# A change to a kernel

A Trainium2 kernel in raw Bass. Each change is traced through the code before it is run; then its result is given, and at the end why.

## The inputs

From the reference program:

~~~python
D_MODEL = 1024
BATCH = 1
SEQ = 512
DEPTH = 1
PLE_DIM = 256
SB_HEADS = 8
SB_HEAD_DIM = 64
SB_BLOCK = 128
RET_HEADS = 8
RET_QK_DIM = 64
RET_V_DIM = 128
RET_CHUNK = 128
ROPE_BASE = 10000.0
D_FF = 2816
CONV_WIDTH = 3
EPS = 1e-6
SB_W = SB_HEADS * SB_HEAD_DIM
RET_QK_W = RET_HEADS * RET_QK_DIM
RET_V_W = RET_HEADS * RET_V_DIM
IN_SPLITS = (SB_W, SB_W, SB_W, RET_QK_W, RET_QK_W, RET_V_W, RET_V_W, D_MODEL, D_MODEL)
D_IN = SB_W * 3 + RET_QK_W * 2 + RET_V_W * 2 + D_MODEL * 2
kernel_name = "hybrid_stickbreak_retention_convglu_ple"
_drawn_inputs = setup_inputs
def setup_inputs(seed: int = 0) -> dict:
    key = jax.random.key(seed)
    ks = jax.random.split(key, 20)
    def nrm(k, shape, fan_in):
        return jax.random.normal(k, shape, jnp.float32) * (fan_in ** -0.5)
    def gain(k, shape):
        return 1.0 + 0.1 * jax.random.normal(k, shape, jnp.float32)
    L = DEPTH
    return {
        "x": jax.random.normal(ks[0], (BATCH, SEQ, D_MODEL), jnp.float32),
        "p": jax.random.normal(ks[1], (DEPTH, BATCH, SEQ, PLE_DIM), jnp.float32),
        "g_mix": gain(ks[2], (L, D_MODEL)),
        "w_in": nrm(ks[3], (L, D_MODEL, D_IN), D_MODEL),
        "sb_q_gain": gain(ks[4], (L, SB_HEADS, SB_HEAD_DIM)),
        "sb_k_gain": gain(ks[5], (L, SB_HEADS, SB_HEAD_DIM)),
        "ret_norm_gain": gain(ks[6], (L, RET_HEADS, RET_V_DIM)),
        "w_branch_sb": nrm(ks[7], (L, SB_W, D_MODEL), SB_W),
        "w_branch_ret": nrm(ks[8], (L, RET_V_W, D_MODEL), RET_V_W),
        "w_out": nrm(ks[9], (L, D_MODEL, D_MODEL), D_MODEL),
        "g_ffn": gain(ks[10], (L, D_MODEL)),
        "w_up": nrm(ks[11], (L, D_MODEL, 2 * D_FF), D_MODEL),
        "conv_w": nrm(ks[12], (L, CONV_WIDTH, D_FF), CONV_WIDTH),
        "conv_b": 0.02 * jax.random.normal(ks[13], (L, D_FF), jnp.float32),
        "w_down": nrm(ks[14], (L, D_FF, D_MODEL), D_FF),
        "g_ple": gain(ks[15], (L, D_MODEL)),
        "w_ple_gate": nrm(ks[16], (L, D_MODEL, D_MODEL), D_MODEL),
        "w_ple_proj": nrm(ks[17], (L, PLE_DIM, D_MODEL), PLE_DIM),
    }
def setup_inputs(seed=0):
    import zlib
    import numpy as np
    out = dict(_drawn_inputs(seed))
    spreads = {}
    factors = {'sb_q_gain': 3.773, 'sb_k_gain': 3.613, 'conv_b': 6.035, 'g_ple': 3.797}
    for name, (base, spread) in spreads.items():
        noise = np.random.default_rng([zlib.crc32(name.encode()), seed]).standard_normal(out[name].shape)
        drawn = base * np.exp(spread * noise) if base else spread * noise
        out[name] = __import__('jax').numpy.asarray(drawn.astype(out[name].dtype))
    for name, factor in factors.items():
        out[name] = (out[name] * factor).astype(out[name].dtype)
    return out
~~~

## The kernel

This version passes the check below. Parts that the changes do not touch are left out, as marked.

~~~python
from contextlib import ExitStack
import concourse.bass as bass
from concourse import mybir
F32 = mybir.dt.float32
F32R = mybir.dt.float32r
I32 = mybir.dt.int32
ALU = mybir.AluOpType
ACT = mybir.ActivationFunctionType
P = 128
SEQ = 512
D = 1024
KD = D // P
NT = SEQ // P
PAIRS = 4
FB = 2816 // P
PB = 256 // P
EPS = 1e-6
RING = 3
SLOTS = 9
RAW_OF = {0: 0, 1: 1, 2: 2, 3: 3, 4: 4, 7: 5, 8: 6}
RAWS = 7
RAW_X = 8
# ... lines 23 to 27 left out
DOWN_K = (8, 8, 6)
PLE0 = DOWN0 + 3 * KD
PLET0 = DOWN0 + KD
T_H, T_YR, T_YS = 0, 8, 16
T_SBQ, T_SBK, T_SBV = 20, 21, 22
T_RQ, T_RK, T_RV = 23, 24, 25
T_AT = 27
T_YQ = 27
T_SQ = 31
T_X0 = 8
T_M = 20
T_G = 8
T_P = 30
N_TILES = 32
A_X = 0
A_RAW, A_SQ, A_SQY, A_SWAP, A_Y = 0, 2, 3, 4, 5
A_FAC, A_COS, A_G, A_T = 9, 10, 12, 14
A_AT, A_CP = 14, 16
A_YE, A_YX = 16, 14
A_SG = (10, 14, 8)
A_RS, A_ACC, A_CONV, A_C, A_SQR, A_U = 8, 9, 10, 12, 13, 16
A_P = 14
N_F32 = 18
H_ORDER = (0, 1, 2, 4, 3, 5, 6, 7)
C_ONES, C_BLOCK, C_IDENT, C_NEGU, C_NEG1, C_MASK = range(6)
N_CONST = 6
G_MIX, G_FFN, G_PLE, G_RET, G_SBQ, G_SBK = 0, 8, 16, 24, 32, 36
N_GAIN = 40
def build(nc, xT, pT, w_in, w_a, w_b, w_out, w_up, w_down, w_pg, w_pp, g_mix, g_ffn, g_ple, g_ret, g_sbq, g_sbk,
          conv_w, conv_b, consts, decay, rope, outT):
    with ExitStack() as ctx:
        def sb(name, shape, dt):
            return ctx.enter_context(nc.sbuf_tensor(name, shape, dt))
        def sem(name):
            return ctx.enter_context(nc.semaphore(name))
        hi = sb("hi", [P, N_TILES, SEQ], F32R)
        lo = sb("lo", [P, N_TILES, SEQ], F32R)
        fs = sb("fs", [P, N_F32, SEQ], F32)
        fs_flat = fs[:, :, :].rearrange("p t n -> p (t n)")
        w_f = [sb(f"w_f{r}", [P, 8, P], F32) for r in range(RING)]
        w_hi = [sb(f"w_hi{r}", [P, 8, P], F32R) for r in range(RING)]
        w_lo = [sb(f"w_lo{r}", [P, 8, P], F32R) for r in range(RING)]
        cst = sb("cst", [P, N_CONST, P], F32)
        ones_r = sb("ones_r", [P, P], F32R)
        mrev = sb("mrev", [P, SEQ], F32)
        block_r = sb("block_r", [P, P], F32R)
        rfac = sb("rfac", [P, 1], F32)
        gain = sb("gain", [P, N_GAIN, 1], F32)
        cw = sb("cw", [P, 4, FB, 1], F32)
        eps = sb("eps", [P, 1], F32)
        bank = [ctx.enter_context(nc.psum_tensor(f"dense{b}", [P, SEQ], F32)) for b in range(3)]
        z = ctx.enter_context(nc.psum_tensor("z", [P, 2, SEQ], F32))
        aty = ctx.enter_context(nc.psum_tensor("aty", [P, 3, SEQ], F32))
        misc, ybank = aty[:, 0, :], aty[:, 2, :]
        s_wdma = [sem(f"s_wdma{r}") for r in range(RING)]
        s_whi, s_wlo, s_used = sem("s_whi"), sem("s_wlo"), sem("s_used")
        s_cst, s_gmix, s_gain, s_eps, s_cr = sem("s_cst"), sem("s_gmix"), sem("s_gain"), sem("s_eps"), sem("s_cr")
        s_x = [sem(f"s_x{i}") for i in range(4)]
        s_xsq, s_xst, s_rope, s_dec = sem("s_xsq"), sem("s_xst"), sem("s_rope"), sem("s_dec")
        s_xhi, s_xlo, s_xacc = sem("s_xhi"), sem("s_xlo"), sem("s_xacc")
        s_xln, s_xrs, s_hf, s_hhi, s_h = sem("s_xln"), sem("s_xrs"), sem("s_hf"), sem("s_hhi"), sem("s_h")
        s_evac = sem("s_evac")
        s_raw_done = sem("s_raw_done")
        s_sq, s_stat, s_rs, s_nrm, s_nhi = sem("s_sq"), sem("s_stat"), sem("s_rs"), sem("s_nrm"), sem("s_nhi")
        s_sqhi, s_sqlo = sem("s_sqhi"), sem("s_sqlo")
# ... lines 93 to 95 left out
        s_misc = sem("s_misc")
        s_z, s_beta, s_f, s_scan, s_a = sem("s_z"), sem("s_beta"), sem("s_f"), sem("s_scan"), sem("s_a")
        s_tr, s_athi, s_atlo = sem("s_tr"), sem("s_athi"), sem("s_atlo")
# ... lines 99 to 115 left out
        def read(tile):
            return tile - (OUT0 - 17)
        def a_sq(j, t):
            return A_T + t if isinstance(j, int) else A_SQ
        def keys(i):
            return P * (i + 1)
        def group(g):
            return ((3,), (2, 0), (1,))[g]
# ... lines 124 to 138 left out
        def r_pair(t, i):
            at = T_AT + 2 * (i % 2)
            return t[:, at:at + 2, 0:width(i)]
# ... lines 142 to 147 left out
        def norm_y_pair():
            return fs[:, A_SQY:A_SQY + 5:4, :]
        block = ctx.enter_context(nc.Block())
        @block.sync
        def _(sp):
            def load(c, r, src, kt, first=False):
                if not first:
                    sp.wait_ge(s_wlo, c - 2)
                sp.dma_start(w_f[r][:, 0:kt, :], src).then_inc(s_wdma[r], 16)
            def load_x(i):
                sp.dma_start(fs[:, A_X + 2 * i:A_X + 2 * i + 2, :], xT[:, 2 * i:2 * i + 2, :]).then_inc(s_x[i], 16)
            load(0, 0, w_in[0], 8, first=True)
            for i in range(4):
                load_x(i)
            load(1, 1, w_in[1], 8, first=True)
            sp.dma_start(cst[:, :, :], consts).then_inc(s_cst, 16)
            load(2, 2, w_in[2], 8, first=True)
# ... lines 165 to 242 left out
                pool.dma_start(gain[:, col:col + n, 0], src).then_inc(s_gain, 16)
            pool.dma_start(cw[:, 0:3, :, 0], conv_w).then_inc(s_cw, 16)
            pool.dma_start(cw[:, 3, :, 0], conv_b).then_inc(s_cw, 16)
        @block.tensor
        def _(pe):
            mm = nc.tensor.matmul
            def split3(out, w1, w0, x1, x0, start, stop, skip=False):
                mm(out, w1, x1, start=start, stop=False, skip_group_check=skip)
                mm(out, w1, x0, start=False, stop=False, skip_group_check=skip)
                return mm(out, w0, x1, start=False, stop=stop, skip_group_check=skip)
            def chunk(c, r, b, kt, tile0, hooks=None, k_first=0, last=True, before=None):
                pe.wait_ge(s_wlo, c + 1)
                for k in range(kt):
                    if before and k in before:
                        pe.wait_ge(*before[k])
                    ins = split3(bank[b][:, :], w_hi[r][:, k, :], w_lo[r][:, k, :], hi[:, tile0 + k, :],
                                 lo[:, tile0 + k, :], start=(k_first + k == 0), stop=(last and k == kt - 1))
                    if k == kt - 1:
                        ins.then_inc(s_used, 1)
                    if hooks and k in hooks:
                        hooks[k]()
            def stat(w, src, done):
                return mm(misc, cst[:, w, :], fs[:, src, :], start=True, stop=True).then_inc(done, 1)
            def stat_qk(j, t, free):
                if isinstance(j, int):
                    pe.wait_ge(s_sq, t + 1)
                    pe.wait_ge(*free)
                    stat(C_BLOCK, a_sq(j, t), s_stat)
                else:
                    pe.wait_ge(s_sqlo, 2 * j + t - 1)
                    pe.wait_ge(*free)
                    mm(misc, block_r[:, :], hi[:, T_SQ, :], start=True, stop=False)
                    mm(misc, block_r[:, :], lo[:, T_SQ, :], start=False, stop=True).then_inc(s_stat, 1)
# ... lines 276 to 310 left out
            def sb_turn(j, g):
                if g == 0:
                    pe.wait_ge(s_raw_done, RAWS * j + 3)
                    if not isinstance(j, int):
                        pe.wait_ge(s_misc, 3 * j + 2)
                else:
                    pe.wait_ge(s_atlo, 3 * j + g)
# ... lines 318 to 323 left out
            def sb_values(j, hd, kb):
                if hd == 0 and kb == NT - 1:
                    pe.wait_ge(s_raw_done, RAWS * j + 3)
                    if not isinstance(j, int):
                        pe.wait_ge(s_yraw, j)
                if hd == 1 and kb == NT - 1:
                    pe.wait_ge(s_ysraw, 2 * j + 1)
# ... lines 331 to 355 left out
                                 r_pair(hi, i)[:, hd, :], r_pair(lo, i)[:, hd, :], start=(i == 0), stop=(i == NT - 1),
                                 skip=True)
                ins.then_inc(s_vr, 1)
            def free_bank(j, s):
                pe.wait_ge(s_evac, SLOTS * j + s - 2)
            def front(j, prev, first_chunk, tail=False):
                def at(f, *a):
                    return lambda: f(*a)
                places = {(0, 1): at(r_scores, prev, 0), (0, 3): at(turn_v, prev, 8, (s_raw_done, RAWS * j - 1)),
                          (0, 6): at(r_scores, prev, 1), (1, 0): at(r_values, prev, 0), (1, 3): at(r_scores, prev, 2),
                          (1, 6): at(r_values, prev, 1), (2, 0): at(r_scores, prev, 3), (2, 2): at(r_values, prev, 2),
                          (2, 5): at(r_values, prev, 3)}
                if not tail:
                    places[1, 4] = at(stat_qk, j, 0, (s_raw_done, RAWS * j))
                    places[2, 4] = at(stat_qk, j, 1, (s_misc, 3 * j))
                for s in range(3):
                    free_bank(j, s)
                    chunk(first_chunk + s, s, s, KD, T_H, {k: places[s, k] for k in range(KD) if (s, k) in places})
            def back(j, prev):
                def at(f, *a):
                    return lambda: f(*a)
                places = {(5, 2): at(sb_scores, j, 1), (5, 3): at(sb_turn, j, 0), (6, 0): at(sb_values, j, 0, 3),
                          (6, 3): at(sb_scores, j, 2), (6, 4): at(sb_turn, j, 1), (7, 0): at(sb_values, j, 0, 2),
                          (7, 2): at(sb_turn, j, 2), (7, 5): at(sb_values, j, 0, 1), (7, 6): at(sb_values, j, 0, 0),
                          (8, 0): at(sb_values, j, 1, 3), (8, 1): at(sb_values, j, 1, 2),
                          (8, 2): at(sb_values, j, 1, 1), (8, 3): at(sb_values, j, 1, 0),
                          (8, 6): at(turn_v, j, 7, (s_atlo, 3 * j + 3))}
                if prev is None:
                    places[3, 1] = at(stat_qk, 0, 1, (s_misc, 1))
                    places[3, 7] = at(sb_scores, j, 0)
                    places[4, 2] = at(turn_v, 0, 2, (s_misc, 2))
                else:
                    places[3, 3] = at(turn_v, j, 2, (s_misc, 3 * j + 1))
                    places[3, 4] = at(sb_scores, j, 0)
                    places[3, 5] = at(stat_y, prev)
                for s in range(3, SLOTS):
                    free_bank(j, s)
                    hooks = {k: places[s, k] for k in range(KD) if (s, k) in places}
                    raw = prev is None and s < RAW_X
                    before = {k: (s_h, 1 + max(H_ORDER.index(x) for x in range(k + 1)))
                              for k in range(KD)} if prev is None and s == RAW_X else None
                    chunk(SLOTS * j + s, s % RING, s % 3, KD, T_X0 if raw else T_H, hooks, before=before)
            def stat_x():
                pe.wait_ge(s_cst, 16)
                pe.wait_ge(s_xacc, KD)
                stat(C_ONES, A_G, s_xst)
            chunk(0, 0, 0, KD, T_X0, before={k: (s_xlo, k + 1) for k in range(KD)})
            chunk(1, 1, 1, KD, T_X0, {6: stat_x})
            chunk(2, 2, 2, KD, T_X0, {7: lambda: stat_qk(0, 0, (s_xrs, 1))})
            back(0, None)
            with pe.Fori(1, PAIRS) as j:
                front(j, j - 1, SLOTS * j)
# ... lines 408 to 480 left out
        def _(act):
            def run(out, src, func, done, **kw):
                return nc.scalar.activation(out, src, func, **kw).then_inc(done, 1)
            def ln_exp_tables():
                nc.scalar.preload_act_table_set("natural_log_exp_and_others")
            act.dma_start(gain[:, G_MIX:G_MIX + KD, 0], g_mix).then_inc(s_gmix, 16)
            act.wait_ge(s_eps, 1)
            ln_exp_tables()
            def high(third, r, kt=8, first=False):
                act.wait_ge(s_wdma[r], 16 * (third + 1))
                if not first:
                    act.wait_ge(s_used, 3 * third + r - 2)
                nc.scalar.copy(w_hi[r][:, 0:kt, :], w_f[r][:, 0:kt, :]).then_inc(s_whi, 1)
            def raw_square(k):
                if k >= 4:
                    act.wait_ge(s_xacc, k - 3)
                run(fs[:, A_T + k % 4, :], fs[:, A_X + k, :], ACT.Square, s_xsq)
            act.wait_ge(s_gmix, 16)
            for k in range(KD):
                if k == 0:
                    high(0, 0, first=True)
                if k % 2 == 0:
                    act.wait_ge(s_x[k // 2], 16)
                run(hi[:, T_X0 + k, :], fs[:, A_X + k, :], ACT.Identity, s_xhi, scale=gain[:, G_MIX + k, :])
                if k in (3, 5):
                    raw_square(k // 2 - 1)
# ... lines 507 to 520 left out
            def square_high(j, t):
                act.wait_ge(s_evac, SLOTS * j + t + 1)
                if t == 0:
                    act.wait_ge(s_ysum, 2 * j)
                else:
                    act.wait_ge(s_stat, 2 * j + 1)
                run(hi[:, T_SQ, :], fs[:, A_RAW + t, :], ACT.Square, s_sqhi)
            def norm_qk(j, t, free):
                act.wait_ge(s_stat, 2 * j + t + 1)
                sq = fs[:, a_sq(j, t), :]
                run(sq, misc, ACT.Ln, s_misc, scale=1.0 / 64, bias=eps[:, :])
                act.wait_ge(s_misc, free)
                run(sq, sq, ACT.Exp, s_rs, scale=-0.5)
# ... lines 534 to 537 left out
                run(norm_y_pair(), norm_y_pair(), ACT.Exp, s_yrs, scale=-0.5)
            def high_qk(j, t):
                act.wait_ge(s_nrm, 2 * j + t + 1)
                nc.scalar.copy(hi[:, T_SBQ + t, :], fs[:, A_RAW + t, :]).then_inc(s_nhi, 1)
            def high_rot(j, t):
                act.wait_ge(s_fac, 2 * j + t + 1)
                nc.scalar.copy(hi[:, T_RQ + t, :], fs[:, A_RAW + (3 + t) % 2, :]).then_inc(s_rhi, 1)
# ... lines 545 to 570 left out
            def sigmoid_tables():
                nc.scalar.preload_act_table_set("sigmoid_and_others")
# ... lines 573 to 577 left out
            def y_out(j, hd):
                act.wait_ge(s_ysum, 2 * j + hd + 1)
                nc.scalar.copy(fs[:, A_YE + hd, :], ybank).then_inc(s_ysraw, 1)
# ... lines 581 to 587 left out
            def sb_factors(j, g):
                act.wait_ge(s_z, 3 * j + g + 1)
                if g == 0 and not isinstance(j, int):
                    act.wait_ge(s_ysadd, 2 * j)
                if g or not isinstance(j, int):
                    act.wait_ge(s_tr, 3 * j + g)
                zz = z[:, :, 0:group_width(g)]
                run(fs[:, A_AT:A_AT + 2, 0:group_width(g)], zz, ACT.Sigmoid, s_beta)
                act.wait_ge(s_beta, 3 * j + g + 1)
                run(zz, zz, ACT.Sigmoid, s_f, scale=-1.0)
            def sb_high(j, g):
                act.wait_ge(s_tr, 3 * j + g + 1)
                first = 0
                for to in turned_to(g):
                    n = len(range(10)[to]) * P
                    ins = nc.scalar.copy(at_blocks(hi)[:, :, to, :],
                                         aty[:, 0:2, first:first + n].rearrange("p h (b c) -> p h b c", c=P))
                    first += n
                ins.then_inc(s_athi, 1)
            def ahead(j, s):
                q = s + 2
                high(3 * j + q // 3, q % 3)
            def start():
                high(0, 2, first=True)
                act.wait_ge(s_xst, 1)
                run(fs[:, A_RS, :], misc, ACT.Ln, s_xln, scale=1.0 / D, bias=eps[:, :])
                act.wait_ge(s_xln, 1)
                run(fs[:, A_RS, :], fs[:, A_RS, :], ACT.Exp, s_xrs, scale=-0.5)
                high_h(0)
                ahead(0, 1)
                high_h(1)
                norm_qk(0, 0, 1)
                ahead(0, 2)
                high_qk(0, 0)
                norm_qk(0, 1, 2)
                sigmoid_tables()
                high_qk(0, 1)
                high_h(2)
                high_h(4)
            def high_h(k):
                act.wait_ge(s_hf, H_ORDER.index(k) + 1)
                nc.scalar.copy(hi[:, T_H + k, :], fs[:, A_X + k, :]).then_inc(s_hhi, 1)
            def front(j, prev):
                evac(prev, 8)
                y_move(prev, 1)
                r_high(prev, 0)
                ahead(j, 0)
                high_v(prev, 2)
                r_high(prev, 1)
                evac(j, 0)
                square_high(j, 0)
                ahead(j, 1)
                r_high(prev, 2)
                norm_qk(j, 0, 3 * j)
                evac(j, 1)
                r_high(prev, 3)
                square_high(j, 1)
                high_qk(j, 0)
                ahead(j, 2)
                norm_qk(j, 1, 3 * j + 1)
                y_raw(prev)
                high_qk(j, 1)
                y_square(prev)
            def first_back():
                sb_factors(0, 0)
                ahead(0, 3)
                high_v(0, 0)
                high_h(3)
                ahead(0, 4)
                high_h(5)
                sb_high(0, 0)
                sb_factors(0, 1)
                ahead(0, 5)
                sb_high(0, 1)
                sb_factors(0, 2)
                high_h(6)
                ahead(0, 6)
                sb_high(0, 2)
                high_rot(0, 0)
                y_out(0, 0)
                ahead(0, 7)
                high_h(7)
                silu(0)
                high_rot(0, 1)
                y_move(0, 0)
                y_out(0, 1)
                ahead(0, 8)
                high_v(0, 1)
            def back(j, prev):
                evac(j, 2)
                ahead(j, 3)
                high_v(j, 0)
                y_high(prev)
                norm_y(prev, 3 * j + 2)
                sigmoid_tables()
                sb_factors(j, 0)
                evac(j, 3)
                ahead(j, 4)
                evac(j, 4)
                sb_high(j, 0)
                sb_factors(j, 1)
                ahead(j, 5)
                evac(j, 5)
                sb_high(j, 1)
                sb_factors(j, 2)
                ahead(j, 6)
                sb_high(j, 2)
                evac(j, 6)
                high_y(prev)
                high_rot(j, 0)
                y_out(j, 0)
                ahead(j, 7)
                evac(j, 7)
                silu(j)
                high_rot(j, 1)
                y_move(j, 0)
                y_out(j, 1)
                ahead(j, 8)
                high_v(j, 1)
# ... lines 707 to 848 left out
        def _(dve):
            def tt(out, a, b, op, done):
                return nc.vector.tensor_tensor(out, a, b, op).then_inc(done, 1)
            def stt(out, a, scalar, b, op0, op1, done):
                return nc.vector.scalar_tensor_tensor(out=out, in0=a, scalar=scalar, in1=b, op0=op0,
                                                      op1=op1).then_inc(done, 1)
            def low(third, r, kt=8):
                dve.wait_ge(s_whi, 3 * third + r + 1)
                tt(w_lo[r][:, 0:kt, :], w_f[r][:, 0:kt, :], w_hi[r][:, 0:kt, :], ALU.subtract, s_wlo)
            nc.vector.memset(eps[:, :], EPS).then_inc(s_eps, 1)
            def raw_split(k):
                dve.wait_ge(s_xhi, k + 1)
                stt(lo[:, T_X0 + k, :], fs[:, A_X + k, :], gain[:, G_MIX + k, :], hi[:, T_X0 + k, :], ALU.mult,
                    ALU.subtract, s_xlo)
            def raw_sum(k):
                acc, sq = fs[:, A_G, :], fs[:, A_T + k % 4, :]
                dve.wait_ge(s_xsq, k + 1)
                if k == 0:
                    nc.vector.tensor_copy(acc, sq).then_inc(s_xacc, 1)
                else:
                    dve.wait_ge(s_xacc, k)
                    tt(acc, acc, sq, ALU.add, s_xacc)
            low(0, 0)
            dve.wait_ge(s_gmix, 16)
            for k in range(KD):
                raw_split(k)
                if k in (3, 5):
                    raw_sum(k // 2 - 1)
            low(0, 1)
            for k in range(2, KD):
                raw_sum(k)
            low(0, 2)
            dve.wait_ge(s_cst, 16)
            nc.vector.tensor_copy(ones_r[:, :], cst[:, C_ONES, :]).then_inc(s_cr, 1)
            nc.vector.memset(mrev[:, 0:SEQ], 0.0).then_inc(s_cr, 1)
            dve.wait_ge(s_cr, 2)
            tt(mrev[:, 1:P + 1], cst[:, C_IDENT, ::-1], cst[:, C_IDENT, ::-1], ALU.mult, s_cr)
            stt(cst[:, C_NEGU, :], cst[:, C_NEGU, :], 1.0, cst[:, C_IDENT, :], ALU.add, ALU.add, s_cr)
            nc.vector.tensor_copy(block_r[:, :], cst[:, C_BLOCK, :]).then_inc(s_cr, 1)
            dve.wait_ge(s_xacc, KD)
            nc.vector.memset(fs[:, A_CP:A_CP + 2, 0:1], 0.0).then_inc(s_cr, 1)
            dve.wait_ge(s_gain, 16 * 5)
            g8 = gain[:, G_SBQ:G_SBQ + PAIRS, 0]
            nc.vector.tensor_scalar(g8, g8, 0.125, None, ALU.mult).then_inc(s_cr, 1)
            dve.wait_ge(s_cr, 7)
            def normed(k):
                x = fs[:, A_X + k, :]
                stt(x, x, gain[:, G_MIX + k, :], fs[:, A_RS, :], ALU.mult, ALU.mult, s_hf)
            def low_h(k):
                dve.wait_ge(s_hhi, H_ORDER.index(k) + 1)
                tt(lo[:, T_H + k, :], fs[:, A_X + k, :], hi[:, T_H + k, :], ALU.subtract, s_h)
            def evac_x(s):
                dve.wait_ge(s_used, s + 1)
                if s < 2:
                    dve.wait_ge(s_h, s + 1)
                elif s in RAW_OF:
                    dve.wait_ge(s_raw_done, RAW_OF[s] - 1)
                dst = A_RAW + RAW_OF[s] % 2 if s in RAW_OF else A_G + s - 5
                tt(fs[:, dst, :], bank[s % 3][:, :], fs[:, A_RS, :], ALU.mult, s_evac)
            def square(j, t):
                dve.wait_ge(s_evac, SLOTS * j + t + 1)
                r = fs[:, A_RAW + t, :]
                if t == 1 and not isinstance(j, int):
                    dve.wait_ge(s_nrm, 2 * j + 1)
                tt(fs[:, a_sq(j, t), :], r, r, ALU.mult, s_sq)
# ... lines 914 to 916 left out
                tt(lo[:, T_SQ, :], fs[:, A_SQ, :], hi[:, T_SQ, :], ALU.subtract, s_sqlo)
            def norm(j, t):
                dve.wait_ge(s_rs, 2 * j + t + 1)
                r = fs[:, A_RAW + t, :]
                col = (G_SBQ, G_SBK)[t]
                stt(r, r, gain[:, col + j, :], fs[:, a_sq(j, t), :], ALU.mult, ALU.mult, s_nrm)
            def low_qk(j, t):
                dve.wait_ge(s_nhi, 2 * j + t + 1)
                tt(lo[:, T_SBQ + t, :], fs[:, A_RAW + t, :], hi[:, T_SBQ + t, :], ALU.subtract, s_raw_done)
            def rotate(j, t):
                dve.wait_ge(s_swap, 64 * (2 * j + t + 1))
                raw, other = fs[:, A_RAW + (3 + t) % 2, :], fs[:, A_SWAP, :]
                tt(raw, raw, fs[:, A_COS, :], ALU.mult, s_rmul)
                tt(other, other, fs[:, A_COS + 1, :], ALU.mult, s_rmul)
# ... lines 931 to 945 left out
            def low_rot(j, t):
                dve.wait_ge(s_rhi, 2 * j + t + 1)
                tt(lo[:, T_RQ + t, :], fs[:, A_RAW + (3 + t) % 2, :], hi[:, T_RQ + t, :], ALU.subtract, s_raw_done)
# ... lines 949 to 983 left out
            def sb_weights(j, g):
                dve.wait_ge(s_f, 3 * j + g + 1)
                if g or not isinstance(j, int):
                    dve.wait_ge(s_a, 3 * j + g)
                if g == 0 and not isinstance(j, int):
                    dve.wait_ge(s_yslo, j)
                def scan(hd, to, width, last):
                    skip = 1 if to == 0 else 0
                    nc.vector.tensor_tensor_scan(fs[:, A_CP + hd, to + skip:to + width],
                                                 z[:, hd, last - skip:last - width:-1],
                                                 mrev[:, skip:width], 0.0, ALU.mult, ALU.max).then_inc(s_scan, 1)
                for hd in range(2):
                    if g == 1:
                        scan(hd, P, 3 * P, 3 * P)
                        scan(hd, 0, P, SEQ)
                    else:
                        scan(hd, 0, group_width(g), group_width(g))
                dve.wait_ge(s_scan, 8 * j + (2, 6, 8)[g])
                a = fs[:, A_AT:A_AT + 2, 0:group_width(g)]
                tt(a, a, fs[:, A_CP:A_CP + 2, group_width(g) - 1::-1], ALU.mult, s_a)
            def sb_low(j, g):
                dve.wait_ge(s_athi, 3 * j + g + 1)
                first = 0
                for to in turned_to(g):
                    n = len(range(10)[to]) * P
                    ins = nc.vector.tensor_tensor(at_blocks(lo)[:, :, to, :],
                                                  aty[:, 0:2, first:first + n].rearrange("p h (b c) -> p h b c", c=P),
                                                  at_blocks(hi)[:, :, to, :], ALU.subtract)
                    first += n
                ins.then_inc(s_atlo, 1)
# ... lines 1014 to 1021 left out
            def ahead(j, s):
                q = s + 2
                low(3 * j + q // 3, q % 3)
            def start():
                dve.wait_ge(s_xrs, 1)
                normed(0)
                normed(1)
                low_h(0)
                evac_x(0)
                square(0, 0)
                ahead(0, 1)
                low_h(1)
                evac_x(1)
                square(0, 1)
                normed(2)
                norm(0, 0)
                ahead(0, 2)
                low_qk(0, 0)
                norm(0, 1)
                low_qk(0, 1)
                low_h(2)
                normed(4)
                evac_x(2)
                dve.wait_ge(s_rope, 16)
            def turned(j, t):
                rotate(j, t)
                rotate_sum(j, t)
                decayed(j, t)
            def first_back():
                low_h(4)
                ahead(0, 3)
                normed(3)
                sb_weights(0, 0)
                evac_x(3)
                low_v(0, 0)
                low_h(3)
                normed(5)
                ahead(0, 4)
                evac_x(4)
                low_h(5)
                sb_low(0, 0)
                sb_weights(0, 1)
                ahead(0, 5)
                evac_x(5)
                sb_low(0, 1)
                sb_weights(0, 2)
                normed(6)
                ahead(0, 6)
                sb_low(0, 2)
                low_h(6)
                normed(7)
                evac_x(6)
                turned(0, 0)
                low_rot(0, 0)
                ahead(0, 7)
                low_h(7)
                evac_x(7)
                turned(0, 1)
                low_rot(0, 1)
                ahead(0, 8)
                low_v(0, 1)
            def front(j, prev):
                r_masked(prev, 0)
                r_low(prev, 0)
                ahead(j, 0)
                low_v(prev, 2)
                r_masked(prev, 1)
                r_low(prev, 1)
                square(j, 0)
                square_low(j, 0)
                ahead(j, 1)
                r_masked(prev, 2)
                r_low(prev, 2)
                norm(j, 0)
                y_add(prev)
                square(j, 1)
                r_masked(prev, 3)
                r_low(prev, 3)
                square_low(j, 1)
                low_qk(j, 0)
                ahead(j, 2)
                norm(j, 1)
                low_qk(j, 1)
                y_square_low(prev)
            def back(j, prev):
                ahead(j, 3)
                low_v(j, 0)
                y_low(prev)
                y_norm(prev)
                y_swish(prev)
                sb_weights(j, 0)
                ahead(j, 4)
                sb_low(j, 0)
                sb_weights(j, 1)
                ahead(j, 5)
                sb_low(j, 1)
                sb_weights(j, 2)
                ahead(j, 6)
                sb_low(j, 2)
                turned(j, 0)
                low_rot(j, 0)
                ahead(j, 7)
                turned(j, 1)
                low_rot(j, 1)
                low_y(prev)
                ahead(j, 8)
                low_v(j, 1)
# ... lines 1129 to 1321 left out
def kernel(**inputs):
# ... lines 1323 to 1351 left out
    for name, value in laid.items():
        value = np.ascontiguousarray(value)
        arrays[f"in_{name}"] = value
        args.append(nc.dram_tensor(f"in_{name}", value.shape, mybir.dt.from_np(value.dtype), kind="ExternalInput").ap())
    args.append(nc.dram_tensor("out_t", (KD, P, SEQ), F32, kind="ExternalOutput").ap())
# ... lines 1357 to 1360 left out
~~~

## The check

Each version is built for the chip and then run in the instruction-level simulator with its race detector on. The run must end, and the outputs must be finite and agree with the reference within bounds. A version can fail by a data race, a semaphore race, a deadlock, NaN or inf, wrong values, a read of memory that it has not written, or a refusal by the build. The simulator fills memory that was never written with NaN and refuses most reads of bytes that still belong to an earlier tile.

## Change 1, to the kernel above

~~~diff
--- before.py
+++ after.py
@@ -82,7 +82,8 @@
         s_wdma = [sem(f"s_wdma{r}") for r in range(RING)]
         s_whi, s_wlo, s_used = sem("s_whi"), sem("s_wlo"), sem("s_used")
         s_cst, s_gmix, s_gain, s_eps, s_cr = sem("s_cst"), sem("s_gmix"), sem("s_gain"), sem("s_eps"), sem("s_cr")
-        s_x = [sem(f"s_x{i}") for i in range(4)]
+        s_x = [sem(f"s_x{i}") for i in range(5)]
+        s_warm, s_w0, s_w0hi = sem("s_warm"), sem("s_w0"), sem("s_w0hi")
         s_xsq, s_xst, s_rope, s_dec = sem("s_xsq"), sem("s_xst"), sem("s_rope"), sem("s_dec")
         s_xhi, s_xlo, s_xacc = sem("s_xhi"), sem("s_xlo"), sem("s_xacc")
         s_xln, s_xrs, s_hf, s_hhi, s_h = sem("s_xln"), sem("s_xrs"), sem("s_hf"), sem("s_hhi"), sem("s_h")
@@ -117,6 +118,8 @@
             return tile - (OUT0 - 17)
         def a_sq(j, t):
             return A_T + t if isinstance(j, int) else A_SQ
+        def a_raw(j, t):
+            return A_G + t if isinstance(j, int) else A_RAW + t
         def keys(i):
             return P * (i + 1)
         def group(g):
@@ -154,11 +157,10 @@
                 if not first:
                     sp.wait_ge(s_wlo, c - 2)
                 sp.dma_start(w_f[r][:, 0:kt, :], src).then_inc(s_wdma[r], 16)
-            def load_x(i):
-                sp.dma_start(fs[:, A_X + 2 * i:A_X + 2 * i + 2, :], xT[:, 2 * i:2 * i + 2, :]).then_inc(s_x[i], 16)
-            load(0, 0, w_in[0], 8, first=True)
-            for i in range(4):
-                load_x(i)
+            sp.dma_start(w_f[0][:, 0:4, :], w_in[0][:, 0:4, :]).then_inc(s_w0, 16)
+            sp.dma_start(fs[:, A_X, :], xT[:, 0, :]).then_inc(s_x[0], 16)
+            sp.dma_start(w_f[0][:, 4:8, :], w_in[0][:, 4:8, :]).then_inc(s_wdma[0], 16)
+            sp.dma_start(fs[:, A_X + 4:A_X + 6, :], xT[:, 4:6, :]).then_inc(s_x[3], 16)
             load(1, 1, w_in[1], 8, first=True)
             sp.dma_start(cst[:, :, :], consts).then_inc(s_cst, 16)
             load(2, 2, w_in[2], 8, first=True)
@@ -243,6 +245,18 @@
                 pool.dma_start(gain[:, col:col + n, 0], src).then_inc(s_gain, 16)
             pool.dma_start(cw[:, 0:3, :, 0], conv_w).then_inc(s_cw, 16)
             pool.dma_start(cw[:, 3, :, 0], conv_b).then_inc(s_cw, 16)
+            nc.gpsimd.memset(mrev[:, :], 0.0).then_inc(s_cr, 1)
+            pool.wait_ge(s_cst, 16)
+            nc.gpsimd.tensor_copy(ones_r[:, :], cst[:, C_ONES, :]).then_inc(s_cr, 1)
+            nc.gpsimd.tensor_copy(block_r[:, :], cst[:, C_BLOCK, :]).then_inc(s_cr, 1)
+            nc.gpsimd.tensor_tensor(cst[:, C_NEGU, :], cst[:, C_NEGU, :], cst[:, C_IDENT, :], ALU.add).then_inc(s_cr, 1)
+            pool.wait_ge(s_cr, 4)
+            nc.gpsimd.tensor_tensor(mrev[:, 1:P + 1], cst[:, C_IDENT, ::-1], cst[:, C_ONES, :], ALU.mult).then_inc(s_cr, 1)
+            nc.gpsimd.tensor_tensor(cst[:, C_NEGU, :], cst[:, C_NEGU, :], cst[:, C_ONES, :], ALU.add).then_inc(s_cr, 1)
+            pool.wait_ge(s_xrs, 1)
+            for n in H_ORDER:
+                x = fs[:, A_X + n, :]
+                nc.gpsimd.tensor_tensor(x, x, fs[:, A_RS, :], ALU.mult).then_inc(s_hf, 1)
         @block.tensor
         def _(pe):
             mm = nc.tensor.matmul
@@ -250,12 +264,14 @@
                 mm(out, w1, x1, start=start, stop=False, skip_group_check=skip)
                 mm(out, w1, x0, start=False, stop=False, skip_group_check=skip)
                 return mm(out, w0, x1, start=False, stop=stop, skip_group_check=skip)
-            def chunk(c, r, b, kt, tile0, hooks=None, k_first=0, last=True, before=None):
-                pe.wait_ge(s_wlo, c + 1)
+            def chunk(c, r, b, kt, tile0, hooks=None, k_first=0, last=True, before=None, out=None):
+                if not (isinstance(c, int) and c == 0):
+                    pe.wait_ge(s_wlo, c + 1)
+                out = bank[b][:, :] if out is None else out
                 for k in range(kt):
                     if before and k in before:
                         pe.wait_ge(*before[k])
-                    ins = split3(bank[b][:, :], w_hi[r][:, k, :], w_lo[r][:, k, :], hi[:, tile0 + k, :],
+                    ins = split3(out, w_hi[r][:, k, :], w_lo[r][:, k, :], hi[:, tile0 + k, :],
                                  lo[:, tile0 + k, :], start=(k_first + k == 0), stop=(last and k == kt - 1))
                     if k == kt - 1:
                         ins.then_inc(s_used, 1)
@@ -311,7 +327,9 @@
             def sb_turn(j, g):
                 if g == 0:
                     pe.wait_ge(s_raw_done, RAWS * j + 3)
-                    if not isinstance(j, int):
+                    if isinstance(j, int):
+                        pe.wait_ge(s_evac, 4)
+                    else:
                         pe.wait_ge(s_misc, 3 * j + 2)
                 else:
                     pe.wait_ge(s_atlo, 3 * j + g)
@@ -324,7 +342,9 @@
             def sb_values(j, hd, kb):
                 if hd == 0 and kb == NT - 1:
                     pe.wait_ge(s_raw_done, RAWS * j + 3)
-                    if not isinstance(j, int):
+                    if isinstance(j, int):
+                        pe.wait_ge(s_evac, 5)
+                    else:
                         pe.wait_ge(s_yraw, j)
                 if hd == 1 and kb == NT - 1:
                     pe.wait_ge(s_ysraw, 2 * j + 1)
@@ -356,6 +376,10 @@
                                  r_pair(hi, i)[:, hd, :], r_pair(lo, i)[:, hd, :], start=(i == 0), stop=(i == NT - 1),
                                  skip=True)
                 ins.then_inc(s_vr, 1)
+            def warm_up():
+                pe.wait_ge(s_warm, 1)
+                for _ in range(10):
+                    mm(aty[:, 2, :], hi[:, T_SQ, 0:P], hi[:, T_SQ, :], start=True, stop=True)
             def free_bank(j, s):
                 pe.wait_ge(s_evac, SLOTS * j + s - 2)
             def front(j, prev, first_chunk, tail=False):
@@ -374,34 +398,42 @@
             def back(j, prev):
                 def at(f, *a):
                     return lambda: f(*a)
-                places = {(5, 2): at(sb_scores, j, 1), (5, 3): at(sb_turn, j, 0), (6, 0): at(sb_values, j, 0, 3),
-                          (6, 3): at(sb_scores, j, 2), (6, 4): at(sb_turn, j, 1), (7, 0): at(sb_values, j, 0, 2),
-                          (7, 2): at(sb_turn, j, 2), (7, 5): at(sb_values, j, 0, 1), (7, 6): at(sb_values, j, 0, 0),
-                          (8, 0): at(sb_values, j, 1, 3), (8, 1): at(sb_values, j, 1, 2),
-                          (8, 2): at(sb_values, j, 1, 1), (8, 3): at(sb_values, j, 1, 0),
-                          (8, 6): at(turn_v, j, 7, (s_atlo, 3 * j + 3))}
                 if prev is None:
-                    places[3, 1] = at(stat_qk, 0, 1, (s_misc, 1))
-                    places[3, 7] = at(sb_scores, j, 0)
-                    places[4, 2] = at(turn_v, 0, 2, (s_misc, 2))
+                    places = {(3, 1): at(stat_qk, 0, 1, (s_misc, 1)), (3, 7): at(sb_scores, j, 0),
+                              (4, 2): at(turn_v, 0, 2, (s_misc, 2)), (5, 0): at(sb_scores, j, 1),
+                              (5, 2): at(sb_turn, j, 0), (5, 7): at(sb_values, j, 0, 3), (6, 1): at(sb_scores, j, 2),
+                              (6, 3): at(sb_turn, j, 1), (7, 0): at(sb_values, j, 0, 2), (7, 3): at(sb_turn, j, 2),
+                              (7, 6): at(sb_values, j, 0, 1), (7, 7): at(sb_values, j, 0, 0)}
+                    later = 1
                 else:
-                    places[3, 3] = at(turn_v, j, 2, (s_misc, 3 * j + 1))
-                    places[3, 4] = at(sb_scores, j, 0)
-                    places[3, 5] = at(stat_y, prev)
+                    places = {(3, 3): at(turn_v, j, 2, (s_misc, 3 * j + 1)), (3, 4): at(sb_scores, j, 0),
+                              (3, 5): at(stat_y, prev), (5, 2): at(sb_scores, j, 1), (5, 3): at(sb_turn, j, 0),
+                              (6, 0): at(sb_values, j, 0, 3), (6, 3): at(sb_scores, j, 2), (6, 4): at(sb_turn, j, 1),
+                              (7, 0): at(sb_values, j, 0, 2), (7, 2): at(sb_turn, j, 2),
+                              (7, 5): at(sb_values, j, 0, 1), (7, 6): at(sb_values, j, 0, 0)}
+                    later = 0
+                places[8, later] = at(sb_values, j, 1, 3)
+                places[8, later + 1] = at(sb_values, j, 1, 2)
+                places[8, later + 2] = at(sb_values, j, 1, 1)
+                places[8, later + 3] = at(sb_values, j, 1, 0)
+                places[8, 6] = at(turn_v, j, 7, (s_atlo, 3 * j + 3))
                 for s in range(3, SLOTS):
-                    free_bank(j, s)
+                    if prev is not None or s in (5, 8):
+                        free_bank(j, s)
                     hooks = {k: places[s, k] for k in range(KD) if (s, k) in places}
                     raw = prev is None and s < RAW_X
                     before = {k: (s_h, 1 + max(H_ORDER.index(x) for x in range(k + 1)))
                               for k in range(KD)} if prev is None and s == RAW_X else None
-                    chunk(SLOTS * j + s, s % RING, s % 3, KD, T_X0 if raw else T_H, hooks, before=before)
+                    out = aty[:, s - 2, :] if prev is None and s in (3, 4) else None
+                    chunk(SLOTS * j + s, s % RING, s % 3, KD, T_X0 if raw else T_H, hooks, before=before, out=out)
             def stat_x():
                 pe.wait_ge(s_cst, 16)
                 pe.wait_ge(s_xacc, KD)
                 stat(C_ONES, A_G, s_xst)
+            warm_up()
             chunk(0, 0, 0, KD, T_X0, before={k: (s_xlo, k + 1) for k in range(KD)})
-            chunk(1, 1, 1, KD, T_X0, {6: stat_x})
-            chunk(2, 2, 2, KD, T_X0, {7: lambda: stat_qk(0, 0, (s_xrs, 1))})
+            chunk(1, 1, 1, KD, T_X0)
+            chunk(2, 2, 2, KD, T_X0, {2: stat_x, 7: lambda: stat_qk(0, 0, (s_xrs, 1))})
             back(0, None)
             with pe.Fori(1, PAIRS) as j:
                 front(j, j - 1, SLOTS * j)
@@ -484,6 +516,8 @@
             def ln_exp_tables():
                 nc.scalar.preload_act_table_set("natural_log_exp_and_others")
             act.dma_start(gain[:, G_MIX:G_MIX + KD, 0], g_mix).then_inc(s_gmix, 16)
+            for i, n in ((1, 1), (2, 2), (4, 6)):
+                act.dma_start(fs[:, A_X + n:A_X + n + min(i, 2), :], xT[:, n:n + min(i, 2), :]).then_inc(s_x[i], 16)
             act.wait_ge(s_eps, 1)
             ln_exp_tables()
             def high(third, r, kt=8, first=False):
@@ -495,12 +529,15 @@
                 if k >= 4:
                     act.wait_ge(s_xacc, k - 3)
                 run(fs[:, A_T + k % 4, :], fs[:, A_X + k, :], ACT.Square, s_xsq)
+            act.wait_ge(s_w0, 16)
+            nc.scalar.copy(w_hi[0][:, 0:4, :], w_f[0][:, 0:4, :]).then_inc(s_w0hi, 1)
             act.wait_ge(s_gmix, 16)
             for k in range(KD):
-                if k == 0:
-                    high(0, 0, first=True)
-                if k % 2 == 0:
-                    act.wait_ge(s_x[k // 2], 16)
+                if k == 2:
+                    act.wait_ge(s_wdma[0], 16)
+                    nc.scalar.copy(w_hi[0][:, 4:8, :], w_f[0][:, 4:8, :]).then_inc(s_whi, 1)
+                if k < 2 or k % 2 == 0:
+                    act.wait_ge(s_x[(0, 1, 2, 2, 3, 3, 4, 4)[k]], 16)
                 run(hi[:, T_X0 + k, :], fs[:, A_X + k, :], ACT.Identity, s_xhi, scale=gain[:, G_MIX + k, :])
                 if k in (3, 5):
                     raw_square(k // 2 - 1)
@@ -524,7 +561,7 @@
                     act.wait_ge(s_ysum, 2 * j)
                 else:
                     act.wait_ge(s_stat, 2 * j + 1)
-                run(hi[:, T_SQ, :], fs[:, A_RAW + t, :], ACT.Square, s_sqhi)
+                run(hi[:, T_SQ, :], fs[:, a_raw(j, t), :], ACT.Square, s_sqhi)
             def norm_qk(j, t, free):
                 act.wait_ge(s_stat, 2 * j + t + 1)
                 sq = fs[:, a_sq(j, t), :]
@@ -538,7 +575,7 @@
                 run(norm_y_pair(), norm_y_pair(), ACT.Exp, s_yrs, scale=-0.5)
             def high_qk(j, t):
                 act.wait_ge(s_nrm, 2 * j + t + 1)
-                nc.scalar.copy(hi[:, T_SBQ + t, :], fs[:, A_RAW + t, :]).then_inc(s_nhi, 1)
+                nc.scalar.copy(hi[:, T_SBQ + t, :], fs[:, a_raw(j, t), :]).then_inc(s_nhi, 1)
             def high_rot(j, t):
                 act.wait_ge(s_fac, 2 * j + t + 1)
                 nc.scalar.copy(hi[:, T_RQ + t, :], fs[:, A_RAW + (3 + t) % 2, :]).then_inc(s_rhi, 1)
@@ -609,24 +646,24 @@
                 high(3 * j + q // 3, q % 3)
             def start():
                 high(0, 2, first=True)
+                ahead(0, 1)
                 act.wait_ge(s_xst, 1)
                 run(fs[:, A_RS, :], misc, ACT.Ln, s_xln, scale=1.0 / D, bias=eps[:, :])
                 act.wait_ge(s_xln, 1)
                 run(fs[:, A_RS, :], fs[:, A_RS, :], ACT.Exp, s_xrs, scale=-0.5)
+                ahead(0, 2)
+                norm_qk(0, 0, 1)
                 high_h(0)
-                ahead(0, 1)
-                high_h(1)
-                norm_qk(0, 0, 1)
-                ahead(0, 2)
                 high_qk(0, 0)
                 norm_qk(0, 1, 2)
+                high_qk(0, 1)
                 sigmoid_tables()
-                high_qk(0, 1)
-                high_h(2)
-                high_h(4)
+                high_h(1)
+                ahead(0, 3)
             def high_h(k):
                 act.wait_ge(s_hf, H_ORDER.index(k) + 1)
-                nc.scalar.copy(hi[:, T_H + k, :], fs[:, A_X + k, :]).then_inc(s_hhi, 1)
+                nc.scalar.activation(hi[:, T_H + k, :], fs[:, A_X + k, :], ACT.Identity,
+                                     scale=gain[:, G_MIX + k, :]).then_inc(s_hhi, 1)
             def front(j, prev):
                 evac(prev, 8)
                 y_move(prev, 1)
@@ -650,18 +687,19 @@
                 y_square(prev)
             def first_back():
                 sb_factors(0, 0)
-                ahead(0, 3)
                 high_v(0, 0)
-                high_h(3)
+                high_h(2)
                 ahead(0, 4)
-                high_h(5)
+                high_h(4)
                 sb_high(0, 0)
                 sb_factors(0, 1)
+                high_h(3)
                 ahead(0, 5)
+                high_h(5)
                 sb_high(0, 1)
                 sb_factors(0, 2)
+                ahead(0, 6)
                 high_h(6)
-                ahead(0, 6)
                 sb_high(0, 2)
                 high_rot(0, 0)
                 y_out(0, 0)
@@ -856,6 +894,7 @@
                 dve.wait_ge(s_whi, 3 * third + r + 1)
                 tt(w_lo[r][:, 0:kt, :], w_f[r][:, 0:kt, :], w_hi[r][:, 0:kt, :], ALU.subtract, s_wlo)
             nc.vector.memset(eps[:, :], EPS).then_inc(s_eps, 1)
+            nc.vector.memset(hi[:, T_SQ, :].bitcast(F32), 0.0).then_inc(s_warm, 1)
             def raw_split(k):
                 dve.wait_ge(s_xhi, k + 1)
                 stt(lo[:, T_X0 + k, :], fs[:, A_X + k, :], gain[:, G_MIX + k, :], hi[:, T_X0 + k, :], ALU.mult,
@@ -868,46 +907,50 @@
                 else:
                     dve.wait_ge(s_xacc, k)
                     tt(acc, acc, sq, ALU.add, s_xacc)
-            low(0, 0)
+            dve.wait_ge(s_w0hi, 1)
+            nc.vector.tensor_tensor(w_lo[0][:, 0:4, :], w_f[0][:, 0:4, :], w_hi[0][:, 0:4, :], ALU.subtract)
             dve.wait_ge(s_gmix, 16)
             for k in range(KD):
+                if k == 2:
+                    dve.wait_ge(s_whi, 1)
+                    tt(w_lo[0][:, 4:8, :], w_f[0][:, 4:8, :], w_hi[0][:, 4:8, :], ALU.subtract, s_wlo)
                 raw_split(k)
                 if k in (3, 5):
                     raw_sum(k // 2 - 1)
             low(0, 1)
-            for k in range(2, KD):
+            for k in range(2, 6):
                 raw_sum(k)
             low(0, 2)
-            dve.wait_ge(s_cst, 16)
-            nc.vector.tensor_copy(ones_r[:, :], cst[:, C_ONES, :]).then_inc(s_cr, 1)
-            nc.vector.memset(mrev[:, 0:SEQ], 0.0).then_inc(s_cr, 1)
-            dve.wait_ge(s_cr, 2)
-            tt(mrev[:, 1:P + 1], cst[:, C_IDENT, ::-1], cst[:, C_IDENT, ::-1], ALU.mult, s_cr)
-            stt(cst[:, C_NEGU, :], cst[:, C_NEGU, :], 1.0, cst[:, C_IDENT, :], ALU.add, ALU.add, s_cr)
-            nc.vector.tensor_copy(block_r[:, :], cst[:, C_BLOCK, :]).then_inc(s_cr, 1)
+            for k in range(6, KD):
+                raw_sum(k)
             dve.wait_ge(s_xacc, KD)
             nc.vector.memset(fs[:, A_CP:A_CP + 2, 0:1], 0.0).then_inc(s_cr, 1)
             dve.wait_ge(s_gain, 16 * 5)
             g8 = gain[:, G_SBQ:G_SBQ + PAIRS, 0]
             nc.vector.tensor_scalar(g8, g8, 0.125, None, ALU.mult).then_inc(s_cr, 1)
-            dve.wait_ge(s_cr, 7)
-            def normed(k):
-                x = fs[:, A_X + k, :]
-                stt(x, x, gain[:, G_MIX + k, :], fs[:, A_RS, :], ALU.mult, ALU.mult, s_hf)
             def low_h(k):
                 dve.wait_ge(s_hhi, H_ORDER.index(k) + 1)
-                tt(lo[:, T_H + k, :], fs[:, A_X + k, :], hi[:, T_H + k, :], ALU.subtract, s_h)
+                stt(lo[:, T_H + k, :], fs[:, A_X + k, :], gain[:, G_MIX + k, :], hi[:, T_H + k, :], ALU.mult,
+                    ALU.subtract, s_h)
             def evac_x(s):
                 dve.wait_ge(s_used, s + 1)
                 if s < 2:
-                    dve.wait_ge(s_h, s + 1)
+                    dst = a_raw(0, s)
                 elif s in RAW_OF:
-                    dve.wait_ge(s_raw_done, RAW_OF[s] - 1)
-                dst = A_RAW + RAW_OF[s] % 2 if s in RAW_OF else A_G + s - 5
-                tt(fs[:, dst, :], bank[s % 3][:, :], fs[:, A_RS, :], ALU.mult, s_evac)
+                    dve.wait_ge(s_h, 2)
+                    if s == 4:
+                        dve.wait_ge(s_raw_done, 3)
+                    elif s == 7:
+                        dve.wait_ge(s_raw_done, 4)
+                    dst = A_RAW + RAW_OF[s] % 2
+                else:
+                    dve.wait_ge(s_raw_done, 2)
+                    dst = A_G + s - 5
+                src = aty[:, s - 2, :] if s in (3, 4) else bank[s % 3][:, :]
+                tt(fs[:, dst, :], src, fs[:, A_RS, :], ALU.mult, s_evac)
             def square(j, t):
                 dve.wait_ge(s_evac, SLOTS * j + t + 1)
-                r = fs[:, A_RAW + t, :]
+                r = fs[:, a_raw(j, t), :]
                 if t == 1 and not isinstance(j, int):
                     dve.wait_ge(s_nrm, 2 * j + 1)
                 tt(fs[:, a_sq(j, t), :], r, r, ALU.mult, s_sq)
@@ -917,12 +960,12 @@
                 tt(lo[:, T_SQ, :], fs[:, A_SQ, :], hi[:, T_SQ, :], ALU.subtract, s_sqlo)
             def norm(j, t):
                 dve.wait_ge(s_rs, 2 * j + t + 1)
-                r = fs[:, A_RAW + t, :]
+                r = fs[:, a_raw(j, t), :]
                 col = (G_SBQ, G_SBK)[t]
                 stt(r, r, gain[:, col + j, :], fs[:, a_sq(j, t), :], ALU.mult, ALU.mult, s_nrm)
             def low_qk(j, t):
                 dve.wait_ge(s_nhi, 2 * j + t + 1)
-                tt(lo[:, T_SBQ + t, :], fs[:, A_RAW + t, :], hi[:, T_SBQ + t, :], ALU.subtract, s_raw_done)
+                tt(lo[:, T_SBQ + t, :], fs[:, a_raw(j, t), :], hi[:, T_SBQ + t, :], ALU.subtract, s_raw_done)
             def rotate(j, t):
                 dve.wait_ge(s_swap, 64 * (2 * j + t + 1))
                 raw, other = fs[:, A_RAW + (3 + t) % 2, :], fs[:, A_SWAP, :]
@@ -1023,54 +1066,47 @@
                 q = s + 2
                 low(3 * j + q // 3, q % 3)
             def start():
+                ahead(0, 1)
                 dve.wait_ge(s_xrs, 1)
-                normed(0)
-                normed(1)
-                low_h(0)
+                dve.wait_ge(s_cr, 8)
                 evac_x(0)
                 square(0, 0)
-                ahead(0, 1)
-                low_h(1)
                 evac_x(1)
                 square(0, 1)
-                normed(2)
+                ahead(0, 2)
                 norm(0, 0)
-                ahead(0, 2)
+                low_h(0)
                 low_qk(0, 0)
                 norm(0, 1)
                 low_qk(0, 1)
-                low_h(2)
-                normed(4)
+                low_h(1)
                 evac_x(2)
+                ahead(0, 3)
                 dve.wait_ge(s_rope, 16)
             def turned(j, t):
                 rotate(j, t)
                 rotate_sum(j, t)
                 decayed(j, t)
             def first_back():
-                low_h(4)
-                ahead(0, 3)
-                normed(3)
                 sb_weights(0, 0)
                 evac_x(3)
                 low_v(0, 0)
-                low_h(3)
-                normed(5)
+                low_h(2)
                 ahead(0, 4)
                 evac_x(4)
-                low_h(5)
+                low_h(4)
                 sb_low(0, 0)
                 sb_weights(0, 1)
+                low_h(3)
                 ahead(0, 5)
                 evac_x(5)
+                low_h(5)
                 sb_low(0, 1)
                 sb_weights(0, 2)
-                normed(6)
                 ahead(0, 6)
+                evac_x(6)
+                low_h(6)
                 sb_low(0, 2)
-                low_h(6)
-                normed(7)
-                evac_x(6)
                 turned(0, 0)
                 low_rot(0, 0)
                 ahead(0, 7)
~~~

### Trace

1. The diff, in order.
   - Semaphores: `s_x` grows to 5; `s_warm`, `s_w0`, `s_w0hi` are new. `a_raw(0, t)` is fs tile 12+t for the first pair.
   - SP: weight chunk 0 loads in two halves; x tiles 0 and 4:6 load there.
   - Pool: writes mrev, ones_r, block_r and cst NEGU with six `s_cr` increments, then scales x tiles 0..7 with `s_hf`.
   - PE: chunk 0 loses its `s_wlo` wait; chunks 3 and 4 go to aty banks 1 and 2; `warm_up` writes aty bank 2; `sb_turn` and `sb_values` wait for `s_evac` 4 and 5; `stat_x` moves to (2, 2); some `free_bank` calls go.
   - ACT: x tiles 1, 2:4, 6:8 load there; split weight copy; `high_h` applies the gain; order changed.
   - DVE: memset of hi T_SQ; split `w_lo`; constants removed, two `s_cr` increments left; `normed` removed; `evac_x` waits changed; order changed.

2. x loads. The ACT tuples give n=1 of 1 tile on `s_x[1]`, n=2 of 2 tiles on `s_x[2]`, n=6 of min(4,2)=2 on `s_x[4]`. SP gives tile 0 and tiles 4:6. The reader's index (0,1,2,2,3,3,4,4) matches. Each semaphore has one DMA and is waited at 16.

3. Is chunk 0 safe without `s_wlo`? DVE writes `w_lo[0]` 0:4, then `raw_split(0)` and `raw_split(1)`, then 4:8, then `raw_split(2)`. PE waits `s_xlo` k+1: k=0 needs the first half, k=4 needs 5. The VectorE queue is strict FIFO and, by the Trainium skill on VectorE, a next op does not start before the pipe empties; the later increment covers the older write. `w_hi` halves reach DVE by `s_w0hi` 1 and `s_whi` 1. Load 3 overwrites `w_f[0]` after `s_wlo` 1, which follows both reads. Ordered.

4. Warm-up: 2 operands in hi tile 31, zeroed first, `s_warm` 1 waited; 128x128 by 128x512 into one 2 KiB bank. Chunk 4 later starts in that bank on the same engine with `start=True`. Fine.

5. Does the sum order deadlock? DVE does `raw_sum` 2..5, then `low(0, 2)`, which needs `s_whi` 3 from ACT's `start`. ACT must first finish its raw squares; k=7 needs `s_xacc` 4, supplied by then. No cycle.

6. PSUM banks. Chunk 3 fills aty 1, chunk 4 aty 2; `evac_x(3)` and `evac_x(4)` read them, raising `s_evac` to 4 and 5. `sb_turn(0, 0)` waits 4, `sb_values(0, 0, 3)` waits 5. `stat_qk(0, 1)` uses aty 0 only. Chunk 5 uses bank 2 and waits `s_evac` 3; chunk 6 (bank 0) and 7 (bank 1) follow evacuations 1 and 2, already implied; chunk 8 waits 6. All ordered.

7. fs reuse. `evac_x(0)` writes tile 12 after `s_xrs`, which follows `s_xst`, PE's read of the sum. Tiles 0 and 1 are overwritten by `evac_x(2)` and `evac_x(3)` after `s_h` 2, when x0 and x1 are consumed. `evac_x(4)` waits `s_raw_done` 3, `evac_x(7)` waits 4. Tiles 12, 13 are reused at s=5, 6 after `s_raw_done` 2. Closed.

8. First pair's progress: `ahead(0, 1)` needs `s_used` 1, `ahead(0, 3)` needs 3, both before PE's chunk 5. DVE's `evac_x(6)` needs `s_used` 7; chunk 6 needs `s_wlo` 7 from `ahead(0, 4)`, earlier on DVE. `low_h(7)` comes after `ahead(0, 7)`, and that needs `s_used` 7. No cycle in printed lines.

9. Tile 4 is x4 and also `A_SWAP`. Formerly `low_h(4)` came before `evac_x(3)` on DVE; now it comes after `evac_x(4)`. The issuer of the swap DMA that feeds `rotate(0, 0)` lies in left-out lines. If it leaned on `s_evac` 4 alone, it now overwrites x4 while Pool, ACT or DVE still use it; if it waits on `s_h`, it is ordered. This stays open and cannot carry the verdict.

10. Pool operands: all in SBUF, none in PSUM, so legal. ones_r and block_r reach PE through DVE's `s_cr` 8 before `evac_x(0)`. The total is 6 from Pool plus 2 from DVE, which is 8. That final wait needs every increment.

11. What meets `pool.wait_ge(s_cr, 4)`? Pool's own increments before it are 4: memset, two copies, NEGU + IDENT. The wait is meant to say that they are complete, because the next instructions rewrite `mrev[:, 1:P + 1]` and read NEGU back. But DVE also increments `s_cr` twice: the memset of `fs[:, A_CP:A_CP + 2, 0:1]`, after `s_xacc` 8, and the `g8` scaling, after `s_gain` 80.

12. Is anything ordering these two after Pool's wait? `s_xacc` comes from DVE itself, fed by ACT squares. `s_gain` comes from DMAs that Pool issued before its memset. Neither passes through `s_cst`, Pool's memset or Pool's wait; DVE's first wait on Pool's work is `s_cr` 8, after both increments. `s_cst` is needed by PE's `stat_x`, but DVE's increments come before its `s_xrs` wait. So Pool's count can be 2 or 3 when DVE adds 1 or 2, and the wait for 4 passes with the NEGU add or a copy still pending. Formerly every `s_cr` increment and wait sat on DVE.

13. Could Pool's own order make the wait harmless? The Trainium skill on GPSIMD says consecutive Pool instructions are not a barrier between its cores, though each core takes its own partitions in order; these ops stay within partitions. The data might come out right, yet the wait itself is one that different increments can meet.

14. Weighing: steps 11 and 12 give a fault in printed lines, early in the run and independent of left-out code. Step 9 is possible, later, and would be a data race. Deadlock and wrong values have no support. The forecast is a semaphore race on `s_cr`, with some chance that the check sees Pool's four increments land first and accepts them.

Verdict before the run: it fails with a semaphore race (chance of passing: 20 in 100).

### Result

The version failed with a semaphore race.

~~~text
SemaphoreRace: DVE (I-4265) increments semaphore 110:s_cr from 6 to 7 and is not ordered after Pool (I-566)'s wait for it >= 4, which can be met by Pool (I-560) (incremented it to 1), Pool (I-562) (incremented it to 2), Pool (I-563) (incremented it to 3), Pool (I-564) (incremented it to 4) and also by Pool (I-560) (incremented it to 1), Pool (I-562) (incremented it to 2), Pool (I-563) (incremented it to 3) and this update: on hardware the wait may pass after either.
~~~

## Trying a fix

Steps 11 and 12 found it: DVE (I-4265), raising s_cr from 6 to 7, is one of DVE's two unordered increments, and Pool (I-566)'s wait for 4 means Pool's I-560, I-562, I-563 and I-564. Waiting for Pool's six first orders both and keeps the total 8.

~~~diff
--- before.py
+++ after.py
@@ -925,4 +925,5 @@
                 raw_sum(k)
             dve.wait_ge(s_xacc, KD)
+            dve.wait_ge(s_cr, 6)
             nc.vector.memset(fs[:, A_CP:A_CP + 2, 0:1], 0.0).then_inc(s_cr, 1)
             dve.wait_ge(s_gain, 16 * 5)
~~~

Counts 5 and 6 come only after Pool's wait for 4, so DVE's increments to 7 and 8 now follow that wait. Pool's six need s_cst and nothing printed from DVE after this point, so a deadlock is unlikely. The main risk is the data race of step 9: the swap DMA, in left-out lines, may overwrite x tile 4 before low_h(4) has read it. That could show once this fault is gone. Chance of passing: 52 in 100.

The patched version passed the check.

The run confirms that the added `dve.wait_ge(s_cr, 6)` ends the semaphore race without a deadlock, and that no data race showed in the simulator; the patched version was not run on a chip. It cures the fault. It gives up the overlap of the `A_CP` memset, the `g8` scaling and DVE's `ahead(0, 1)` with Pool's six setup operations. A separate semaphore for Pool's six would keep that overlap.

## Why change 1 failed

The rule behind the message is this: an increment that a wait is not meant to count must be ordered after that wait, or after the increments that it counts. In the first kernel every printed `s_cr` increment and wait was on DVE, in one queue.

On a chip the early pass is real, but harm is unclear. All these Pool operands start at partition 0, so each core rereads only what it wrote, and the Trainium skill on GPSIMD names the hazard for a different core's partitions. DVE's `s_cr` 8 needed all eight. Not run.

The trace in hindsight. The forecast was right. Steps 11 and 12 decided it, with the mechanism that the message prints.

Step 12, "DVE's first wait on Pool's work is `s_cr` 8", is false: `dve.wait_ge(s_gain, 16 * 5)` comes earlier and waits for DMAs that Pool issues, as the same step says. They precede Pool's memset, so the finding stands.

Step 3, "a next op does not start before the pipe empties", is false as a general rule: the Trainium skill on VectorE says that an op that is not held starts earlier, and that DRAIN is no visibility fence.

Step 5 leans on left-out ACT lines and step 9 on the unseen swap DMA. The patched version keeps the order that step 9 questions, so the simulator found no race there; the chip stays open.

Step 14, "some chance that the check sees Pool's four increments land first and accepts them", is false: the message shows Pool's four increments made first, and the version was still refused, because the checker judges how DVE's increment is ordered, not which increments landed first.

To carry over. When setup work moves to a second engine but keeps the old semaphore, list every incrementer of it and check that each increment not meant for an intermediate wait is ordered after that wait, or after the increments that it counts; a final wait for the full total does not protect the intermediate one.
